# A change to a kernel

A Trainium2 kernel in raw Bass. Each change is traced through the code before it is run; then its result is given, and at the end why.

## The inputs

From the reference program:

~~~python
D_MODEL = 1024
BATCH = 1
SEQ = 2048
DEPTH = 1
DEC_BATCH = 1
DEC_SEQ = 32
PAST_LEN = 1024
CHUNK = 64
MIX_WIDTH = D_MODEL
SB_WIDTH = MIX_WIDTH // 2
SB_HEAD_DIM = 64
SB_HEADS = SB_WIDTH // SB_HEAD_DIM
POOL_WIDTH = MIX_WIDTH - SB_WIDTH
POOL_WINDOWS = (2, 4, 8, 16)
POOL_GROUPS = len(POOL_WINDOWS)
POOL_GC = POOL_WIDTH // POOL_GROUPS
POOL_HIST = max(POOL_WINDOWS) - 1
IN_WIDTH = 3 * SB_WIDTH + POOL_WIDTH
D_FF = -(-8 * D_MODEL // (3 * 256)) * 256
Q_BLOCK = 128
ALPHA = (2 * DEPTH) ** 0.25
BETA = (8 * DEPTH) ** -0.25
LN_EPS = 1e-5
kernel_name = "stickbreak_pool_hybrid_stream_step"
_drawn_inputs = setup_inputs
def setup_inputs(seed: int = 0) -> dict:
    key = jax.random.key(seed)
    ks = jax.random.split(key, 16)
    f32 = jnp.float32
    nrm = lambda k_, s: jax.random.normal(k_, s, f32)
    col_scale = jnp.concatenate([jnp.ones((2 * SB_WIDTH,), f32), jnp.full((SB_WIDTH,), BETA, f32),
                                 jnp.ones((POOL_WIDTH,), f32)])
    return {
        "x_prompt": nrm(ks[0], (BATCH, SEQ, D_MODEL)),
        "x_sample": nrm(ks[1], (DEC_BATCH, DEC_SEQ, D_MODEL)),
        "cache_k": nrm(ks[2], (DEC_BATCH, PAST_LEN, SB_HEADS, SB_HEAD_DIM)),
        "cache_v": nrm(ks[3], (DEC_BATCH, PAST_LEN, SB_HEADS, SB_HEAD_DIM)) * BETA,
        "state_pool": nrm(ks[4], (DEC_BATCH, POOL_HIST, POOL_WIDTH)),
        "w_in": nrm(ks[5], (D_MODEL, IN_WIDTH)) * (D_MODEL ** -0.5) * col_scale[None, :],
        "pool_w": nrm(ks[6], (POOL_GROUPS, POOL_GC, POOL_GC)) * (POOL_GC ** -0.5),
        "pool_scale": 1.0 + 0.02 * nrm(ks[7], (POOL_WIDTH,)),
        "w_out": nrm(ks[8], (MIX_WIDTH, D_MODEL)) * (MIX_WIDTH ** -0.5) * BETA,
        "ln1_g": 1.0 + 0.02 * nrm(ks[9], (D_MODEL,)),
        "ln1_b": 0.02 * nrm(ks[10], (D_MODEL,)),
        "w_gate": nrm(ks[11], (D_MODEL, D_FF)) * (D_MODEL ** -0.5),
        "w_up": nrm(ks[12], (D_MODEL, D_FF)) * (D_MODEL ** -0.5) * BETA,
        "w_down": nrm(ks[13], (D_FF, D_MODEL)) * (D_FF ** -0.5) * BETA,
        "ln2_g": 1.0 + 0.02 * nrm(ks[14], (D_MODEL,)),
        "ln2_b": 0.02 * nrm(ks[15], (D_MODEL,)),
    }
def setup_inputs(seed=0):
    import zlib
    import numpy as np
    out = dict(_drawn_inputs(seed))
    spreads = {}
    factors = {'cache_k': 20.968,
     'pool_scale': 22.05,
     'ln1_g': 2.813,
     'ln1_b': 2.873,
     'ln2_g': 8.238,
     'ln2_b': 8.231,
     'cache_v': 4.312}
    for name, (base, spread) in spreads.items():
        noise = np.random.default_rng([zlib.crc32(name.encode()), seed]).standard_normal(out[name].shape)
        drawn = base * np.exp(spread * noise) if base else spread * noise
        out[name] = __import__('jax').numpy.asarray(drawn.astype(out[name].dtype))
    for name, factor in factors.items():
        out[name] = (out[name] * factor).astype(out[name].dtype)
    return out
~~~

## The kernel

This version passes the check below. Parts that the changes do not touch are left out, as marked.

~~~python
import itertools
from collections import namedtuple
from contextlib import ExitStack, contextmanager
import concourse.bass as bass
from concourse import mybir
F32 = mybir.dt.float32
F32R = mybir.dt.float32r
ALU = mybir.AluOpType
ACT = mybir.ActivationFunctionType
P = 128
D = 1024
KD = D // P
SEQ = 2048
DEC = 32
# ... lines 15 to 20 left out
HD = 64
HC = SBW // P
WINDOWS = (2, 4, 8, 16)
HIST = 15
# ... lines 25 to 29 left out
BLOCKS = 4
BT = 4
BW = BT * P
# ... lines 33 to 49 left out
ITEMS = list_items()
N = len(ITEMS)
BASE = [next(n for n in range(N) if ITEMS[n].block == b) for b in range(BLOCKS)] + [N]
def r32(ap):
    return ap.bitcast(F32)
def build(nc, x_prompt, x_sample, cache_k, cache_v, state_pool, w_in, pool_w, pool_scale, w_out,
# ... lines 56 to 61 left out
    sp = state_pool.rearrange("a t c -> (a t) c")
# ... lines 63 to 79 left out
    def sem(n):
        used.append(nc.alloc_semaphore(name=n))
        return used[-1]
# ... lines 83 to 99 left out
    with top:
        passed = nc.alloc_semaphore(name="passed")
        bank = [top.enter_context(nc.psum_tensor(f"bank{i}", [P, 512], F32)) for i in range(8)]
# ... lines 103 to 108 left out
        with phase() as ctx:
            stream(nc, ctx, sem, sb, passed, bank, ident, ident_r, mask, mask_r, maskd_r, eps_t, qT_d, kT_d, kcT_d,
                   vp_d, vs_d, vc_d, mixT_d, xp, xs, ck, cv, sp, w_in, pool_w, pool_scale, w_out, ln1_g, ln1_b,
                   w_gate, w_up, w_down, ln2_g, ln2_b, yp, ys, kp_out, vp_out, ks_out, vs_out, pp_out, ps_out)
def stream(nc, ctx, sem, sb, passed, bank, ident, ident_r, mask, mask_r, maskd_r, eps_t, qT_d, kT_d, kcT_d, vp_d, vs_d, vc_d,
           mixT_d, xp, xs, ck, cv, state, w_in, pool_w, pool_scale, w_out, ln1_g, ln1_b, w_gate, w_up, w_down,
           ln2_g, ln2_b, yp, ys, kp_out, vp_out, ks_out, vs_out, pp_out, ps_out):
    XW = BW + DEC
# ... lines 117 to 123 left out
    ROOM = 67744
# ... lines 125 to 133 left out
        lo = sb(ctx, n, [P, *dims], F32R)
# ... lines 135 to 145 left out
    room_end = nc.sbuf_base
    at = [0]
    def piece(n, dims, dt=F32R, rows=P):
        size = 4
        for x in dims:
            size *= x
        size = -(-size // 32) * 32
        at[0] += size
        assert at[0] <= ROOM
        return nc.alloc_sbuf_tensor_at(n, [rows, *dims], dt, offset=room_end - ROOM + at[0] - size)
    def again(n, dims, dt, rows=P):
        size = 4
        for d in dims:
            size *= d
        return nc.alloc_sbuf_tensor_at(n, [rows, *dims], dt, offset=room_end - ROOM + at[0] - size)
    k_st = [piece(f"k_st{u}", (BW,)) for u in range(RK)]
    v_st = [piece(f"v_st{u}", (BT, P)) for u in range(RV)]
    q_st = [piece(f"q_st{u}", (2, BW)) for u in range(2)]
# ... lines 164 to 172 stand in the diff
    for u in range(2):
        hi, lo = piece(f"wo_hi{u}", (KD, QW)), piece(f"wo_lo{u}", (KD, QW))
        wo.append([hi, lo, again(f"wo_raw{u}", (KD, QW), F32)])
    low = nc.alloc_sbuf_tensor_at("low_rows", [P, D], F32, offset=room_end - ROOM)
    class Places:
        def __init__(self, start, size):
            self.at, self.end = start, start + size
        def tile(self, n, dims, dt=F32R, rows=P):
# ... lines 181 to 187 left out
    SEEN = HIST + 1
    S0 = SEEN + BW + SEEN
# ... lines 190 to 204 left out
    colu, lad, qk, col, vparts, d_parts, nat = ([x, y, y, y] for x, y in zip(
# ... lines 206 to 210 left out
    hist, rcount = first_room.tile("hist", (4, SEEN), F32), first_room.tile("rcount", (SEEN,), F32)
    pw = [weights_room.tile(f"pw{j}", (4, P)) for j in range(2)]
    pscale, halo = weights_room.tile("pscale", (4,), F32), weights_room.tile("halo", (4, SEEN), F32)
    KEY, POOLED, VALUE, QUERY = "kuvq"
    W_COLUMN = {QUERY: 0, KEY: 4, VALUE: 8, POOLED: 12}
    CHUNKS = [(kind, c) for c in range(4) for kind in (POOLED, KEY, VALUE)] + [(QUERY, c) for c in range(4)]
    PS = 64
    NP = BLOCKS * len(CHUNKS)
    def place(n):
        return (n // 16, *CHUNKS[n % 16])
    def done_slot(n):
# ... lines 222 to 227 stand in the diff
        return [(0, BW // 2), (BW // 2, BW // 2)] if m < 2 or m >= 14 else [(0, BW)]
    def work_of(b, s):
        if s < 8 or s >= PS - 8:
            e, part = (s % 8) // 2 % 2, (s % 8) // 4
            return (0 if s < 8 else 14) + e, part, range(4 * (s % 2), 4 * (s % 2) + 4)
# ... lines 233 to 250 left out
        b, kind, c = place(n)
# ... lines 252 to 267 left out
    def order_of(n, kind):
        b, k, c = place(n)
        assert k == kind
        return 4 * b + c
# ... lines 272 to 280 left out
    w_loaded = [sem(f"w_loaded{u}") for u in range(3)]
    x_in = [sem(f"x_in{t}") for t in range(BT + 1)]
    w_hi, w_lo, first_w_lo, p_done = sem("w_hi"), sem("w_lo"), sem("first_w_lo"), sem("p_done")
    p_evicted = [sem(f"p_evicted{u}") for u in range(2)]
    p_hi, p_vhi, p_vlo = sem("p_hi"), sem("p_vhi"), sem("p_vlo")
    nat_turned, nat_done = sem("nat_turned"), sem("nat_done")
# ... lines 287 to 293 stand in the diff
    kc_loaded, kc_turned, kc_hi, kc_lo, kc_stored = (sem(f"kc_{n}") for n in ("loaded", "turned", "hi", "lo", "stored"))
    vc_loaded, vc_hi, vc_lo, vc_stored = (sem(f"vc_{n}") for n in ("loaded", "hi", "lo", "stored"))
    k_loaded, v_loaded = ([sem(f"{n}_loaded{u}") for u in range(r)] for n, r in (("k", RK), ("v", RV)))
    q_loaded = [sem(f"q_loaded{u}") for u in range(2)]
# ... lines 298 to 305 stand in the diff
    bn, var, lnd, rs, centred, normed, shifted = (
        sem(f"n_{n}") for n in ("bn", "var", "ln", "rs", "centred", "normed", "shifted"))
    x_turned, x_hi, x_lo = (sem(f"x_{n}") for n in ("turned", "hi", "lo"))
    g_loaded = [sem(f"g_loaded{u}") for u in range(4)]
    d_loaded = [sem(f"d_loaded{u}") for u in range(2)]
    g_hi, g_lo, u_lo, d_hi, d_lo = (sem(n) for n in ("g_hi", "g_lo", "u_lo", "d_hi", "d_lo"))
    gate_up, sig, silu, prod, h_hi, h_lo, down, summed = (
        sem(f"f_{n}") for n in ("gate_up", "sig", "silu", "prod", "h_hi", "h_lo", "down", "sum"))
    y_stored, filled = sem("y_stored"), sem("filled")
    last_up, last_prod, last_hi, last_lo = (sem(f"last_{n}") for n in ("up", "prod", "hi", "lo"))
    folded = sem("folded")
    blank, made, cast = sem("c_blank"), sem("c_made"), sem("c_cast")
    gain_moved, end_normed, end_shifted = sem("end_gain"), sem("end_normed"), sem("end_shifted")
    GU_BANK, D_BANK, Z_BANK, T_BANK, O_BANK = 0, 2, 4, 6, 7
# ... lines 320 to 323 left out
    for n, it in enumerate(ITEMS):
# ... lines 325 to 334 left out
    def add_load(loads, ring, n, head, last_user, issues):
        j = len(loads)
        old = loads[j - ring] if j >= ring else None
        part = head % 4 if ITEMS[n].sample else 3
# ... lines 339 to 342 left out
    for n, it in enumerate(ITEMS):
# ... lines 344 to 349 left out
                q_of[it.group] = add_load(q_loads, 2, n, it.head, last, 4)
    macro_of_k = {j: n for n, js in k_of.items() for j in js}
# ... lines 352 to 360 stand in the diff
            return slice(0, it.width)
        return slice((u - it.macro) * P if it.first else 0, BW)
    def own_heads(ap):
        return bass.AP(ap.tensor, ap.offset, [ap.ap[0], [P + DEC, 4], [1, DEC]])
    def opens_group(u):
        it = ITEMS[u]
# ... lines 367 to 374 left out
        return next(g for g, (lo, hi) in enumerate(SEGMENTS) if lo <= n < hi)
# ... lines 376 to 383 left out
    LEAD, PIECES = 13, 10
    MIX_SUM, MIX_ADD = LEAD + 3, LEAD + 4
# ... lines 386 to 405 left out
        total, before = sum(weights), 0
# ... lines 407 to 430 left out
    with nc.Block() as block:
        @block.sync
        def _(sp):
            def load_k(j):
# ... lines 435 to 442 left out
                rows = slice(ld.head * HD, ld.head * HD + HD)
# ... lines 444 to 468 left out
            def load_q(j):
# ... lines 470 to 475 left out
                for x, half in ((0, 0), (0, 1), (1, 0), (1, 1)):
# ... lines 477 to 481 left out
                    else:
                        row = ld.head * HD
                        sp.dma_start(own_heads(r32(slot[s, x, 0:DEC])), r32(qT_d[j, row:row + 4 * HD, SEQ:TOK]).rearrange("(h d) t -> d h t", h=4))\
                          .then_inc(q_loaded[ld.slot], 16)
            def store_o(g):
                it = ITEMS[group_last[g]]
                sp.wait_ge(o_lo_done, g + 1)
# ... lines 489 to 499 stand in the diff
                    free = ld.freed_by + lag - (ld.parts_before is not None)
# ... lines 501 to 530 left out
            def load_parameters(which, b):
# ... lines 532 to 534 left out
                for dst, src in zip((gain, bias), (ln1_g, ln1_b) if which == 1 else (ln2_g, ln2_b)):
                    sp.dma_start(dst[:], src.rearrange("(a n) -> a n", a=1).broadcast_to([P, D])).then_inc(par_loaded, 16)
            def load_piece(b, x):
                if x in (0, 5):
                    load_wo(b, x // 5)
                else:
# ... lines 541 to 544 left out
                    if tiles_of(b) > BT and q == 3:
                        to = mixT[0][:, :, BW + j * DEC:XW + j * DEC]
                        sp.dma_start(r32(to), r32(src[:, :, SEQ:TOK])).then_inc(mixT_loaded, 16)
# ... lines 548 to 554 left out
            def load_wo(b, c):
                if c >= 2:
                    sp.wait_ge(m_sums, mix_count(b) + (c - 1) * tiles_of(b))
                sp.dma_start(wo[c % 2][2][:], w_out.rearrange("(k p) n -> p k n", p=P)[:, :, c * QW:(c + 1) * QW])\
# ... lines 559 to 572 stand in the diff
                    for x in range(m * PIECES // LEAD, (m + 1) * PIECES // LEAD):
                        load_piece(b, x)
                for c in (2, 3):
                    if m == MIX_SUM + (c - 1) * nt:
                        load_wo(b, c)
                if m == MIX_SUM + 4 * nt and b < BLOCKS - 1:
# ... lines 579 to 583 left out
            def load_gate(L):
# ... lines 585 to 588 left out
                elif L < 3:
                    sp.wait_ge(p_done, NP - 2 + L)
# ... lines 591 to 606 left out
            def store_y(b, t):
                sp.wait_ge(shifted, ln_tiles[ln_index(2, b)] + t + 1)
                dst = ys if t == BT else yp[b * BW + t * P:b * BW + (t + 1) * P, :]
                sp.dma_start(dst, tile(b, t)[rows_of(t), :]).then_inc(y_stored, 16)
# ... lines 611 to 633 left out
            def store_keys_or_queries(n):
                b, kind, c = place(n)
                sp.wait_ge(p_evicted[n % 2], n // 2 + 1)
                store_pair(n, kT_d if kind == KEY else qT_d, c * P)
            def store_pooled(n):
                sp.wait_ge(pooled_lo, order_of(n, POOLED) + 1)
                store_pair(n, mixT_d, SBW + place(n)[2] * P)
            def store_natural(n):
                b, kind, c = place(n)
                dst, dst_s = (kp_out, ks_out) if kind == KEY else (vp_out, vs_out)
# ... lines 644 to 648 left out
            def store_values(n):
                b, kind, c = place(n)
                sp.wait_ge(p_vlo, order_of(n, VALUE) + 1)
# ... lines 652 to 733 left out
            for b in range(BLOCKS):
# ... lines 735 to 762 left out
                if b < BLOCKS - 1:
                    for d in range(2 * BT):
                        background(next(slot))
# ... lines 766 to 768 left out
            for half in range(2):
                cols = slice(half * 512, half * 512 + 512)
# ... lines 771 to 777 stand in the diff
                it = ITEMS[n]
                z = bank[z_at[n]][:, 0:it.width]
# ... lines 780 to 816 left out
            def values(u, heads=(0,)):
# ... lines 818 to 820 left out
                if opens_group(u) and it.group and 0 in heads:
                    pe.wait_ge(o_low, it.group)
                    pe.wait_ge(o_high, it.group)
# ... lines 824 to 868 left out
            def mixing(b, m):
                j, nt = m - MIX_SUM, tiles_of(b)
# ... lines 871 to 874 left out
                if j == 0:
                    pe.wait_ge(mixT_loaded, 128 * (b + 1) + 32 * (nt > BT))
# ... lines 877 to 921 left out
            def product(b, s):
                m, part, ks = work_of(b, s)
                n = 16 * b + m
# ... lines 925 to 934 stand in the diff
                    pe.wait_ge(x_lo, x_before(b) + (2 if part == 0 else BT + (b == 0)))
                hi, lo, _ = gw[(n + 2) % 3]
                for k in ks:
                    for x, (weight, j) in enumerate(((hi, 0), (hi, 1), (lo, 0))):
                        y = pe.matmul(p_bank(b, n, slice(first, first + w)), weight[:, k, :], x1T[j][:, k, first:first + w],
                                      start=k == 0 and x == 0, stop=k == KD - 1 and x == 2)
                if part == len(parts) - 1 and ks.stop == KD:
                    y.then_inc(p_done, 1)
            def to_natural(n):
                b, kind, c = place(n)
                i = nat_use[n]
                pe.wait_ge(p_evicted[n % 2], n // 2 + 1)
# ... lines 947 to 953 left out
            def turn_tails(n):
# ... lines 955 to 961 stand in the diff
                else:
                    if c:
                        pe.wait_ge(pooled_lo, 4 * b + c)
                    pe.wait_ge(kc_lo, cached_before(b, done_slot(n) + 1 - PS * b))
                    pe.transpose(bank[D_BANK + 1][:, 0:P], colu[b][:, SEEN + BW - P:SEEN + BW], ident[:, :])\
                      .then_inc(tails_turned, 1)
            def pool_product(n):
                b, kind, c = place(n)
                i = order_of(n, POOLED)
                pe.wait_ge(d_lo_done, i + 1)
                if i:
                    pe.wait_ge(pooled_lo, i)
                if cached_before(b, done_slot(n) + 7 - PS * b):
                    pe.wait_ge(kc_lo, cached_before(b, done_slot(n) + 7 - PS * b))
# ... lines 976 to 1021 left out
            def first_gate_and_up(i):
# ... lines 1023 to 1025 left out
                if i % 2 == 0 and half == 0:
                    pe.wait_ge((g_lo, u_lo)[g], 1)
                    pe.wait_ge(p_evicted[g], NP // 2)
# ... lines 1029 to 1122 left out
        def _(act):
            def attention(g, s):
                lo, hi = SEGMENTS[g]
                u = lo + s - AT_V - 1
# ... lines 1127 to 1137 stand in the diff
                    cols = columns(u)
                    act.wait_ge(turn_done, u + 1)
                    if u >= 2:
                        act.wait_ge(av_done, u - 1)
                    act.activation(aT[u % 2][0][:, cols], bank[t_at[u]][:, cols], ACT.Copy).then_inc(aT_hi, 1)
# ... lines 1143 to 1151 left out
                    act.activation(z, z, ACT.Sigmoid, scale=-1.0).then_inc(rest_done, 1)
                u = lo + s - AT_V - 2
# ... lines 1154 to 1160 stand in the diff
                reciprocal_root(i, tiles, op)
            def reciprocal_root(i, tiles, op):
# ... lines 1163 to 1168 left out
            def norm(i, t, op):
# ... lines 1170 to 1172 left out
                act.activation(x, x, ACT.Copy, scale=rstd[:, t:t + 1]).then_inc(normed, 1)
            def mixing(b, m):
                nt = tiles_of(b)
                for c in range(4):
                    if m == (LEAD, LEAD + 1, MIX_SUM + 2 * nt - 1, MIX_SUM + 3 * nt - 1)[c]:
                        act.wait_ge(wo_loaded[c % 2], 16 * (2 * b + c // 2 + 1))
                        hi, _, raw = wo[c % 2]
                        act.activation(hi[:], raw[:], ACT.Copy).then_inc(wo_hi, 1)
# ... lines 1181 to 1196 left out
            def gate_hi(L):
                act.wait_ge(g_loaded[L % 4], 16 * (L // 4 + 1))
                act.activation(gw[L % 4][0][:], gw[L % 4][2][:], ACT.Copy).then_inc(g_hi, 1)
            def down_hi(pair, e):
                act.wait_ge(d_loaded[e], 16 * (pair + 1))
                act.activation(dw[e][0][:], dw[e][2][:], ACT.Copy).then_inc(d_hi, 1)
# ... lines 1203 to 1216 left out
            def hidden_hi(b, p, e):
# ... lines 1218 to 1220 left out
                act.activation(hT[e][0][:, 0:w], hT[e][2][:, 0:w], ACT.Copy).then_inc(h_hi, 1)
# ... lines 1222 to 1228 left out
            def weights_hi(n):
                act.wait_ge(w_loaded[(n + 2) % 3], 16 * (n // 3 + 1))
                hi, _, raw = gw[(n + 2) % 3]
                act.activation(hi[:], raw[:], ACT.Copy).then_inc(w_hi, 1)
# ... lines 1233 to 1245 left out
            def evict(n):
# ... lines 1247 to 1251 left out
                elif kind == QUERY:
                    pair_hi(n, HD ** -0.5).then_inc(p_hi, 1)
                elif kind == VALUE:
                    whole(n).then_inc(p_evicted[n % 2], 1)
                else:
# ... lines 1257 to 1264 left out
                    m.then_inc(p_evicted[n % 2], 1)
            def values_hi(n):
                b, kind, c = place(n)
                act.wait_ge(nat_turned, nat_use[n] + 1)
                if order_of(n, VALUE):
                    act.wait_ge(v_stored, v_stored_before(order_of(n, VALUE)))
# ... lines 1271 to 1311 left out
            for b in range(BLOCKS):
                for s in range(PS):
# ... lines 1314 to 1317 left out
                    if s == 0 and b == 0:
                        weights_hi(1)
                    if s == 1 and b == 0:
                        for t in (2, 3, BT):
                            turned_hi(t, px_bank(0, t), t)
                        weights_hi(2)
                    if s in (PS - 4, PS - 2):
# ... lines 1325 to 1332 stand in the diff
                        differences_hi(done_at[S - 5])
                    if (b, s - 1) in KC_AT:
                        cached_keys_hi(KC_AT.index((b, s - 1)))
                    if S - 8 in done_at and place(done_at[S - 8])[1] == POOLED:
# ... lines 1337 to 1339 left out
            evict(NP - 1)
            gate_hi(1)
            turned_hi(XP + 2, D_BANK, 2)
            for b in range(BLOCKS):
# ... lines 1344 to 1392 left out
                else:
                    for n, (first, w) in enumerate(chunks(b)):
# ... lines 1395 to 1399 left out
                        act.activation(hT[1][0][:, cols], hT[1][2][:, cols], ACT.Copy).then_inc((last_hi, h_hi)[n], 1)
# ... lines 1401 to 1403 left out
            for half in range(2):
                act.activation(bank[Z_BANK + half][:], gain[:, half * 512:half * 512 + 512], ACT.Copy).then_inc(gain_moved, 1)
# ... lines 1406 to 1411 left out
            for half in range(2):
                x = acc_s[:, half * 512:half * 512 + 512]
                act.wait_ge(centred, ln_tiles[last] + BT + 1)
                act.activation(x, x, ACT.Copy, scale=rstd[:, BT:BT + 1]).then_inc(end_normed, 1)
        @block.vector
        def _(dve):
            def attention(g, s):
                lo, hi = SEGMENTS[g]
                u = lo + s - AT_V - 1
# ... lines 1421 to 1435 stand in the diff
                    dve.wait_ge(aT_hi, u + 1)
                    dve.tensor_tensor(aT[u % 2][1][:, cols], bank[t_at[u]][:, cols], r32(aT[u % 2][0][:, cols]),
                                      ALU.subtract).then_inc(aT_lo, 1)
# ... lines 1439 to 1447 left out
                                           ALU.mult, ALU.max).then_inc(left_done, 1)
                u = lo + s - AT_V - 2
# ... lines 1450 to 1456 stand in the diff
                for half in range(2):
                    m = dve.bn_stats(stats[:, t, half, :], tile(b, t)[:, half * 512:half * 512 + 512])
                m.then_inc(bn, 1)
                dve.wait_ge(bn, x + 1)
                dve.sem_inc(passed, 1)
                dve.bn_aggr(mv[:, t, :], stats[:, t, :, :].rearrange("p a b -> p (a b)")).then_inc(var, 1)
            def centre(i, t):
# ... lines 1464 to 1467 left out
                dve.scalar_tensor_tensor(x, x, mv[:, t, 0:1], gain[:], ALU.subtract, ALU.mult).then_inc(centred, 1)
            def fold(done):
                dve.tensor_copy(low[SAMPLE_ROWS, :], acc_s[LOW_ROWS, :]).then_inc(folded, 1)
                dve.wait_ge(folded, done + 1)
            def add_fold(done):
                dve.tensor_tensor(acc_s[SAMPLE_ROWS, :], acc_s[SAMPLE_ROWS, :], low[SAMPLE_ROWS, :], ALU.add).then_inc(folded, 1)
                dve.wait_ge(folded, done + 2)
# ... lines 1475 to 1481 stand in the diff
                j = m - MIX_ADD
                if 0 <= j < 4 * nt:
                    c, t = divmod(j, nt)
                    if j == 0:
                        dve.wait_ge(x_loaded, 16 * (BT * (b + 1) + (nt > BT)))
                    dve.wait_ge(m_sums, mix_count(b) + j + 1)
                    x = tile(b, t)[:, c * QW:(c + 1) * QW]
                    dve.scalar_tensor_tensor(x, x, ALPHA, bank[Z_BANK + j % 2][:, 0:QW], ALU.mult, ALU.add)\
# ... lines 1490 to 1492 left out
                if 0 <= t < BT:
                    dve.wait_ge(m_added, mix_count(b) + 3 * nt + t + 1)
# ... lines 1495 to 1497 left out
                if nt > BT:
                    if t == BT:
                        dve.wait_ge(m_added, mix_count(b) + 4 * nt)
# ... lines 1501 to 1559 left out
            def weights_lo(n):
                dve.wait_ge(w_hi, n + 1)
                hi, lo, raw = gw[(n + 2) % 3]
                dve.tensor_tensor(lo[:], raw[:], r32(hi[:]), ALU.subtract).then_inc(first_w_lo, 1)
            def pair_lo(n):
# ... lines 1565 to 1573 left out
                m.then_inc(p_evicted[n % 2], 1)
            def values_lo(n):
                b, kind, c = place(n)
                dve.wait_ge(p_vhi, order_of(n, VALUE) + 1)
# ... lines 1578 to 1592 left out
            links = itertools.count(1)
            def link(m):
                m.then_inc(u_link, 1)
                dve.wait_ge(u_link, next(links))
# ... lines 1597 to 1615 stand in the diff
                    if b == 0:
                        few = WINDOWS[c] - 1
                        link(m)
                        link(dve.tensor_tensor(d[:, 0:few], src[:, SEEN:SEEN + few], rcount[:, 0:few], ALU.mult))
                        m = dve.tensor_tensor(d[:, 0:few], d[:, 0:few], here[:, SEEN:SEEN + few], ALU.subtract)
                    m.then_inc(d_made, 1)
            def differences_lo(n):
                b, kind, c = place(n)
                w = S0 + DEC - SEEN if b == 0 else BW
                dve.wait_ge(d_hi_done, order_of(n, POOLED) + 1)
                dve.tensor_tensor(d_parts[b][1][:], lad[b][(c + 1) % 2][:, 0:w], r32(d_parts[b][0][:]), ALU.subtract)\
                   .then_inc(d_lo_done, 1)
            def tails(b, c):
# ... lines 1629 to 1633 left out
                if b == 0:
                    dve.tensor_copy(tails_first[:], bank[O_BANK][0:DEC, 0:P]).then_inc(tails_done, 1)
                else:
                    dve.tensor_copy(gain[:, 0:P], bank[D_BANK + 1][:, 0:P]).then_inc(tails_done, 1)
            def pool_lo(n):
                b, kind, c = place(n)
                u = pair_of(n)
                dve.wait_ge(pooled_hi, order_of(n, POOLED) + 1)
# ... lines 1642 to 1648 left out
            def cached_keys_lo(t):
                dve.wait_ge(kc_hi, t + 1)
                dve.tensor_tensor(kparts[:, 1, :, :].rearrange("p c n -> p (c n)"), bank[D_BANK + 1][:],
                                  r32(kparts[:, 0, :, :].rearrange("p c n -> p (c n)")), ALU.subtract).then_inc(kc_lo, 1)
            def turned_lo(done, at, t):
                dve.wait_ge(x_hi, done + 1)
                cols = cols_of(t) if t < BT else slice(BW, XW)
                for q in range(2):
                    src = bank[at + q][:, :].rearrange("p (k n) -> p k n", k=4)
                    to = (slice(None), slice(4 * q, 4 * q + 4), cols)
# ... lines 1659 to 1666 left out
            for h in range(4):
                s = slice(DEC * h, DEC * h + DEC)
                dve.tensor_copy(maskd_r[s, 0:DEC], mask[s, s]).then_inc(cast, 1)
            dve.memset(zero_t[:], 0.0).then_inc(filled, 1)
            dve.memset(acc_s[:], 0.0).then_inc(filled, 1)
# ... lines 1672 to 1678 stand in the diff
            turned_lo(1, px_bank(0, 1), 1)
            for b in range(BLOCKS):
                for s in range(PS):
                    S = PS * b + s
                    background(next(slot))
# ... lines 1684 to 1691 left out
                    if S == 6:
                        for k in range(2):
                            dve.wait_ge(pre_loaded[1], 16)
                            if k == 0:
                                link(dve.tensor_copy(pw[0][:], pw_raw[:]))
                            else:
                                link(dve.tensor_tensor(pw[1][:], pw_raw[:], r32(pw[0][:]), ALU.subtract))
# ... lines 1699 to 1709 stand in the diff
                    if S - 2 in done_at and place(done_at[S - 2])[1] == POOLED and b in (0, BLOCKS - 1):
                        tails(b, place(done_at[S - 2])[2])
# ... lines 1712 to 1811 left out
            for half in range(2):
                x = acc_s[:, half * 512:half * 512 + 512]
                dve.wait_ge(end_normed, half + 1)
                dve.tensor_tensor(x, x, bias[:, half * 512:half * 512 + 512], ALU.add).then_inc(end_shifted, 1)
        @block.gpsimd
        def _(pool):
# ... lines 1818 to 1853 left out
            def affine(i, t):
# ... lines 1855 to 1858 left out
                if t < BT:
                    pool.tensor_tensor(x, x, bias[:], ALU.add).then_inc(shifted, 1)
                else:
                    pool.wait_ge(shifted, done)
                    pool.tensor_tensor(x[SAMPLE_ROWS, :], x[SAMPLE_ROWS, :], bias[SAMPLE_ROWS, :], ALU.add).then_inc(shifted, 1)
# ... lines 1864 to 1873 left out
            def up_lo(L):
                pool.wait_ge(g_hi, L + 1)
                pool.tensor_tensor(gw[L % 4][1][:], gw[L % 4][2][:], r32(gw[L % 4][0][:]), ALU.subtract).then_inc(u_lo, 1)
            def down_lo(pair, e):
                pool.wait_ge(d_hi, 2 * pair + e + 1)
                pool.tensor_tensor(dw[e][1][:], dw[e][2][:], r32(dw[e][0][:]), ALU.subtract).then_inc(d_lo, 1)
            def background(slot):
                for kind, b, s in due.get(slot, ()):
                    (attention, mixing)[kind](b, s)
            def weights_lo(n):
# ... lines 1884 to 1889 stand in the diff
                pool.wait_ge(kc_stored, 32 * (t + 1))
                pool.tensor_copy(vparts_c[:, :, 0, :], src).then_inc(vc_hi, 1)
                pool.wait_ge(vc_hi, t + 1)
                pool.tensor_tensor(vparts_c[:, :, 1, :], src, r32(vparts_c[:, :, 0, :]), ALU.subtract).then_inc(vc_lo, 1)
# ... lines 1894 to 1901 left out
            slot = itertools.count()
            for b in range(BLOCKS):
# ... lines 1904 to 1911 stand in the diff
            for b in range(BLOCKS):
                for p in range(PAIRS):
                    pair = PAIRS * b + p
                    for i in range(4):
                        background(next(slot))
# ... lines 1917 to 1946 left out
def kernel(**inputs):
# ... lines 1948 to 1953 left out
    for name in _INS:
        a = _np.ascontiguousarray(inputs[name])
        arrays[f"in_{name}_dram"] = a
        args.append(nc.dram_tensor(f"in_{name}_dram", a.shape, _mybir.dt.from_np(a.dtype), kind="ExternalInput").ap())
    for i, shape in enumerate(_OUTS):
        args.append(nc.dram_tensor(f"out_{i}_dram", shape, _mybir.dt.float32, kind="ExternalOutput").ap())
# ... lines 1960 to 1962 left out
~~~

## The check

Each version is built for the chip and then run in the instruction-level simulator with its race detector on. The run must end, and the outputs must be finite and agree with the reference within bounds. A version can fail by a data race, a semaphore race, a deadlock, NaN or inf, wrong values, a read of memory that it has not written, or a refusal by the build. The simulator fills memory that was never written with NaN and refuses most reads of bytes that still belong to an earlier tile.

## Change 1, to the kernel above

~~~diff
--- before.py
+++ after.py
@@ -164,9 +164,11 @@
     beta = [piece(f"beta{u}", (BW,), F32) for u in range(RB)]
     left = [piece(f"left{u}", (BW + 8,), F32) for u in range(RL)]
     aT = [[piece(f"aT{u}{j}", (BW,)) for j in range(2)] for u in range(2)]
-    o_hi, o_lo = piece("o_hi", (BW,), F32R, HD), piece("o_lo", (BW,), F32R, HD)
-    o_t = again("o_t", (BW,), F32, HD)
-    o_top = nc.alloc_sbuf_tensor_at("o_top", [HD, BW], F32, offset=room_end - ROOM + at[0] - 8 * BW)
+    o_hi, o_lo = piece("o_hi", (BW,)), piece("o_lo", (BW,))
+    o_t = again("o_t", (BW,), F32)
+    o_top = nc.alloc_sbuf_tensor_at("o_top", [P, BW], F32, offset=room_end - ROOM + at[0] - 8 * BW)
+    def rows_for(g):
+        return slice(0, HD) if g % 2 == 0 else slice(HD, P)
     at[0] = 0
     mixT = [piece(f"mixT{j}", (KD, w)) for j, w in enumerate((XW + DEC, BW))]
     wo = []
@@ -222,6 +224,11 @@
         m = n % 16
         return PS * (n // 16) + (6 + 2 * m if m < 2 else 62 + 2 * (m - 14) if m >= 14 else 4 * m + 4)
     done_at = {done_slot(n): n for n in range(NP)}
+    split_at = {done_slot(n) + (2 if n % 16 == 14 else 3): n + 3 for n in range(NP - 3)}
+    def by_vector(n):
+        return n < 3 or n % 16 == 1
+    def split_count(n):
+        return sum(by_vector(x) == by_vector(n) for x in range(n + 1))
     def parts_of(b, m):
         if b == 0:
             return [(0, BW // 2), (BW // 2, BW // 2 + DEC)]
@@ -287,7 +294,7 @@
     u_link, d_made, d_hi_done, d_lo_done = (sem(f"u_{n}") for n in ("link", "d", "d_hi", "d_lo"))
     pooled, pooled_hi, pooled_lo = sem("pooled"), sem("pooled_hi"), sem("pooled_lo")
     tails_turned, tails_done, hist_turned = sem("tails_turned"), sem("tails_done"), sem("hist_turned")
-    hist_done = sem("hist_done")
+    hist_done, ladder_link, ladder_done = sem("hist_done"), sem("ladder_link"), sem("ladder_done")
     pre_loaded, pre_done = [sem(f"pre_loaded{k}") for k in range(3)], sem("pre_done")
     parts_stored = [sem(f"parts_stored{u}") for u in range(2)]
     nat_stored, v_stored, tails_stored = sem("nat_stored"), sem("v_stored"), sem("tails_stored")
@@ -298,8 +305,8 @@
     q_zeroed, z_parts, av_parts = sem("q_zeroed"), sem("z_parts"), sem("av_parts")
     z_done, beta_done, rest_done, left_done, carry_done, a_done, turn_done, aT_hi, aT_lo, av_done = (
         sem(f"a_{n}") for n in ("z", "beta", "rest", "left", "carry", "a", "turn", "aT_hi", "aT_lo", "av"))
-    o_low, o_high, o_sum, o_hi_done, o_lo_done, o_stored = (
-        sem(f"o_{n}") for n in ("low", "high", "sum", "hi", "lo", "stored"))
+    o_low, o_high, o_sum, o_hi_done, o_lo_done = (sem(f"o_{n}") for n in ("low", "high", "sum", "hi", "lo"))
+    o_stored = [sem(f"o_stored{u}") for u in range(2)]
     mixT_loaded, x_loaded, par_loaded = sem("mixT_loaded"), sem("x_loaded"), sem("par_loaded")
     wo_loaded = [sem(f"wo_loaded{u}") for u in range(2)]
     wo_hi, wo_lo, m_sums, m_added = (sem(n) for n in ("wo_hi", "wo_lo", "m_sums", "m_added"))
@@ -352,9 +359,6 @@
     macro_of_v = {j: n for n, js in v_of.items() for j in js}
     macro_of_q = {j: next(n for n in range(N) if ITEMS[n].group == g) for g, j in q_of.items()}
     group_last = {it.group: n for n, it in enumerate(ITEMS)}
-    o_issues = [0]
-    for g in sorted(group_last):
-        o_issues.append(o_issues[-1] + 2)
     def columns(u):
         it = ITEMS[u]
         if it.sample:
@@ -489,11 +493,11 @@
                 for j, part in enumerate((o_hi, o_lo)):
                     if it.sample:
                         dst = mixT_d[j, it.head * HD:(it.head + 4) * HD, SEQ:TOK].rearrange("(h d) t -> d h t", h=4)
-                        src = part[:, 0:4 * DEC].rearrange("d (h t) -> d h t", h=4)
+                        src = part[rows_for(g), 0:4 * DEC].rearrange("d (h t) -> d h t", h=4)
                     else:
                         dst = mixT_d[j, it.head * HD:(it.head + 1) * HD, it.block * BW:(it.block + 1) * BW]
-                        src = part[:, :]
-                    sp.dma_start(r32(dst), r32(src)).then_inc(o_stored, 16)
+                        src = part[rows_for(g), :]
+                    sp.dma_start(r32(dst), r32(src)).then_inc(o_stored[g % 2], 16)
             def step_of(ld, lag, wanted):
                 free = 0
                 if ld.freed_by is not None:
@@ -559,14 +563,15 @@
                   .then_inc(wo_loaded[c % 2], 16)
             def mixing(b, m):
                 nt = tiles_of(b)
-                t = m - 11
-                if 0 <= t < BT:
+                t = (m - 5) // 3 if b == 0 else m - 11
+                if 0 <= t < BT and (b or m % 3 == 2):
                     if b == 0:
                         sp.wait_ge(x_turned, x_before(3))
                     load_x(b, t)
                 if m == 0:
                     groups = max(it.group for it in ITEMS if it.block == b) + 1
-                    sp.wait_ge(o_stored, 16 * o_issues[groups])
+                    for u in range(2):
+                        sp.wait_ge(o_stored[u], 32 * ((groups + 1 - u) // 2))
                 if m == LEAD:
                     load_parameters(1, b)
                 if m < LEAD:
@@ -771,7 +776,8 @@
                 sp.wait_ge(end_shifted, half + 1)
                 sp.dma_start(ys[:, cols], acc_s[SAMPLE_ROWS, cols]).then_inc(y_stored, 16)
             sp.wait_ge(y_stored, 16 * (BT * BLOCKS + 2))
-            sp.wait_ge(o_stored, 16 * o_issues[-1])
+            for u in range(2):
+                sp.wait_ge(o_stored[u], 32 * ((len(group_last) + 1 - u) // 2))
         @block.tensor
         def _(pe):
             def scores(n, heads):
@@ -925,10 +931,7 @@
                 parts = parts_of(b, m)
                 first, w = parts[part]
                 if part == 0 and ks.start == 0:
-                    if n < 3:
-                        pe.wait_ge(first_w_lo, n + 1)
-                    else:
-                        pe.wait_ge(w_lo, n - 2)
+                    pe.wait_ge(first_w_lo if by_vector(n) else w_lo, split_count(n))
                     if n >= 2:
                         pe.wait_ge(p_evicted[n % 2], n // 2)
                 if m < 2 and ks.start == 0 and len(parts) == 2:
@@ -955,7 +958,7 @@
                 b, kind, c = place(n)
                 pe.wait_ge(p_evicted[n % 2], n // 2 + 1)
                 if b == 0:
-                    pe.wait_ge(hist_done, 1)
+                    pe.wait_ge(hist_done, 2)
                     if c:
                         pe.wait_ge(pooled_lo, c)
                     pe.transpose(bank[O_BANK][0:DEC, 0:P], colu[0][:, S0:S0 + DEC], ident[:, :]).then_inc(tails_turned, 1)
@@ -1127,11 +1130,12 @@
                 if lo <= u < hi and closes_group(u):
                     og = ITEMS[u].group
                     act.wait_ge(av_done, u + 1)
-                    if og:
-                        act.wait_ge(o_stored, 16 * o_issues[og])
-                    to, src = o_t[:, :], bank[O_BANK][HD:P, :]
+                    rows = rows_for(og)
+                    if og > 1:
+                        act.wait_ge(o_stored[og % 2], 32 * (og // 2))
+                    to, src = o_t[rows, :], bank[O_BANK][HD:P, :]
                     if ITEMS[u].sample:
-                        to, src = o_t[:, 0:P].rearrange("d (h t) -> d h t", h=4), own_heads(bank[O_BANK][HD:P, 0:DEC])
+                        to, src = o_t[rows, 0:P].rearrange("d (h t) -> d h t", h=4), own_heads(bank[O_BANK][HD:P, 0:DEC])
                     act.activation(to, src, ACT.Copy).then_inc(o_low, 1)
                 u = lo + s - AT_HI
                 if lo <= u < hi:
@@ -1154,7 +1158,7 @@
                 if lo <= u < hi and closes_group(u):
                     og, w = ITEMS[u].group, P if ITEMS[u].sample else BW
                     act.wait_ge(o_sum, og + 1)
-                    act.activation(o_hi[:, 0:w], o_t[:, 0:w], ACT.Copy).then_inc(o_hi_done, 1)
+                    act.activation(o_hi[rows_for(og), 0:w], o_t[rows_for(og), 0:w], ACT.Copy).then_inc(o_hi_done, 1)
             def deviation(i, tiles, op):
                 act.wait_ge(var, ln_tiles[i] + tiles.stop)
                 act.preload_act_table_set("natural_log_exp_and_others")
@@ -1325,8 +1329,8 @@
                         turned_hi(x_before(b + 1) + (s - PS + 4) // 2, D_BANK, (s - PS + 4) // 2)
                     if S in done_at:
                         evict(done_at[S])
-                    if S - 3 in done_at and done_at[S - 3] + 3 < NP:
-                        weights_hi(done_at[S - 3] + 3)
+                    if S in split_at:
+                        weights_hi(split_at[S])
                     if S - 4 in done_at and place(done_at[S - 4])[1] == VALUE:
                         values_hi(done_at[S - 4])
                     if S - 5 in done_at and place(done_at[S - 5])[1] == POOLED:
@@ -1421,15 +1425,16 @@
                 if lo <= u < hi and closes_group(u):
                     og, w = ITEMS[u].group, P if ITEMS[u].sample else BW
                     dve.wait_ge(av_done, u + 1)
-                    if og:
-                        dve.wait_ge(o_stored, 16 * o_issues[og])
-                    to, src = o_top[:, :], bank[O_BANK][0:HD, :]
+                    rows = rows_for(og)
+                    if og > 1:
+                        dve.wait_ge(o_stored[og % 2], 32 * (og // 2))
+                    to, src = o_top[rows, :], bank[O_BANK][0:HD, :]
                     if ITEMS[u].sample:
-                        to, src = o_top[:, 0:P].rearrange("d (h t) -> d h t", h=4), own_heads(bank[O_BANK][0:HD, 0:DEC])
+                        to, src = o_top[rows, 0:P].rearrange("d (h t) -> d h t", h=4), own_heads(bank[O_BANK][0:HD, 0:DEC])
                     dve.tensor_copy(to, src).then_inc(o_high, 1)
                     dve.wait_ge(o_high, og + 1)
                     dve.wait_ge(o_low, og + 1)
-                    dve.tensor_tensor(o_t[:, 0:w], o_top[:, 0:w], o_t[:, 0:w], ALU.add).then_inc(o_sum, 1)
+                    dve.tensor_tensor(o_t[rows, 0:w], o_top[rows, 0:w], o_t[rows, 0:w], ALU.add).then_inc(o_sum, 1)
                 u = lo + s - AT_HI
                 if lo <= u < hi:
                     cols = columns(u)
@@ -1450,7 +1455,8 @@
                 if lo <= u < hi and closes_group(u):
                     og, w = ITEMS[u].group, P if ITEMS[u].sample else BW
                     dve.wait_ge(o_hi_done, og + 1)
-                    dve.tensor_tensor(o_lo[:, 0:w], o_t[:, 0:w], r32(o_hi[:, 0:w]), ALU.subtract)\
+                    rows = rows_for(og)
+                    dve.tensor_tensor(o_lo[rows, 0:w], o_t[rows, 0:w], r32(o_hi[rows, 0:w]), ALU.subtract)\
                        .then_inc(o_lo_done, 1)
             def statistics(i, t):
                 b, x = LN[i][1], ln_tiles[i] + t
@@ -1475,7 +1481,7 @@
             def mixing(b, m):
                 nt = tiles_of(b)
                 for c in range(4):
-                    if m == (LEAD, LEAD + 1, MIX_SUM + 2 * nt - 1, MIX_SUM + 3 * nt - 1)[c]:
+                    if m == (LEAD + 1, LEAD + 2, MIX_SUM + 2 * nt - 1, MIX_SUM + 3 * nt - 1)[c]:
                         dve.wait_ge(wo_hi, 4 * b + c + 1)
                         hi, lo, raw = wo[c % 2]
                         dve.tensor_tensor(lo[:], raw[:], r32(hi[:]), ALU.subtract).then_inc(wo_lo, 1)
@@ -1597,19 +1603,8 @@
             def difference_step(n, x):
                 b, kind, c = place(n)
                 here, end = colu[b], S0 + DEC if b == 0 else SEEN + BW
-                if x == 0:
-                    if b == 0:
-                        link(dve.tensor_copy(here[:, S0 - SEEN:S0], hist[:, c, :]))
-                    else:
-                        link(dve.tensor_copy(here[:, 0:SEEN], halo[:, c, :]))
-                    dve.wait_ge(p_evicted[n % 2], n // 2 + 1)
-                    if b < BLOCKS - 1:
-                        link(dve.tensor_copy(halo[:, c, :], here[:, BW:SEEN + BW]))
-                if x <= c:
-                    back, dst, src = 1 << x, lad[b][x % 2], lad[b][(x + 1) % 2] if x else here
-                    link(dve.tensor_tensor(dst[:, 2 * back - 1:end], src[:, 2 * back - 1:end],
-                                           src[:, back - 1:end - back], ALU.add))
                 if x == c + 1:
+                    dve.wait_ge(ladder_done, order_of(n, POOLED) + 1)
                     src, d = lad[b][c % 2], lad[b][(c + 1) % 2]
                     m = dve.scalar_tensor_tensor(d[:, 0:end - SEEN], src[:, SEEN:end], 1.0 / WINDOWS[c], here[:, SEEN:end],
                                                  ALU.mult, ALU.subtract)
@@ -1672,7 +1667,7 @@
             dve.wait_ge(filled, 2)
             for t in range(SEEN):
                 dve.memset(rcount[:, t:t + 1], 1.0 / (t + 1))
-            dve.memset(colu[0][:, 0:SEEN], 0.0)
+            dve.memset(colu[0][:, 0:SEEN], 0.0).then_inc(hist_done, 1)
             slot = itertools.count()
             weights_lo(0)
             turned_lo(0, px_bank(0, 0), 0)
@@ -1699,11 +1694,13 @@
                         dve.wait_ge(hist_turned, 1)
                         dve.tensor_copy(hist[:], bank[O_BANK][:, 0:4 * DEC].rearrange("p (g n) -> p g n", g=4)[:, :, 0:SEEN])\
                            .then_inc(hist_done, 1)
-                        dve.wait_ge(hist_done, 1)
+                        dve.wait_ge(hist_done, 2)
                     if s in (PS - 4, PS - 2):
                         turned_lo(x_before(b + 1) + (s - PS + 4) // 2, D_BANK, (s - PS + 4) // 2)
                     if S in done_at and place(done_at[S])[1] in (KEY, QUERY):
                         pair_lo(done_at[S])
+                    if S in split_at and by_vector(split_at[S]):
+                        weights_lo(split_at[S])
                     for x in range(5):
                         if S - x in done_at and place(done_at[S - x])[1] == POOLED:
                             difference_step(done_at[S - x], x)
@@ -1884,6 +1881,30 @@
                 pool.wait_ge(w_hi, n + 1)
                 hi, lo, raw = gw[(n + 2) % 3]
                 pool.tensor_tensor(lo[:], raw[:], r32(hi[:]), ALU.subtract).then_inc(w_lo, 1)
+            links = itertools.count(1)
+            def link(m):
+                m.then_inc(ladder_link, 1)
+                pool.wait_ge(ladder_link, next(links))
+            def ladder_step(n, x):
+                b, kind, c = place(n)
+                here, end = colu[b], S0 + DEC if b == 0 else SEEN + BW
+                if x == 0:
+                    if order_of(n, POOLED):
+                        pool.wait_ge(d_lo_done, order_of(n, POOLED))
+                    if b == 0:
+                        pool.wait_ge(hist_done, 2)
+                        link(pool.tensor_copy(here[:, S0 - SEEN:S0], hist[:, c, :]))
+                    else:
+                        link(pool.tensor_copy(here[:, 0:SEEN], halo[:, c, :]))
+                    pool.wait_ge(p_evicted[n % 2], n // 2 + 1)
+                    if b < BLOCKS - 1:
+                        link(pool.tensor_copy(halo[:, c, :], here[:, BW:SEEN + BW]))
+                if x <= c:
+                    back, dst, src = 1 << x, lad[b][x % 2], lad[b][(x + 1) % 2] if x else here
+                    link(pool.tensor_tensor(dst[:, 2 * back - 1:end], src[:, 2 * back - 1:end],
+                                            src[:, back - 1:end - back], ALU.add))
+                if x == c:
+                    pool.sem_inc(ladder_done, 1)
             def cached_values(t):
                 src = vin[:, :].rearrange("p (h d) -> p h d", h=HEADS)
                 pool.wait_ge(vc_loaded, 16 * (t + 1))
@@ -1904,8 +1925,11 @@
                 for s in range(PS):
                     S = PS * b + s
                     background(next(slot))
-                    if S - 3 in done_at and done_at[S - 3] + 3 < NP:
-                        weights_lo(done_at[S - 3] + 3)
+                    if S in split_at and not by_vector(split_at[S]):
+                        weights_lo(split_at[S])
+                    for x in range(4):
+                        if S - x in done_at and place(done_at[S - x])[1] == POOLED:
+                            ladder_step(done_at[S - x], x)
                     if (b, s - 5) in KC_AT:
                         cached_values(KC_AT.index((b, s - 5)))
             up_lo(1)
~~~

### Trace

**Step 1. The diff, hunk by hunk.**
- `o_hi`, `o_lo`, `o_t`, `o_top` grow from HD to P rows. `rows_for(g)` picks rows 0:64 or 64:128.
- `split_at`, `by_vector` and `split_count` are new.
- Semaphores: `ladder_link` and `ladder_done` are new; `o_stored` becomes two. `o_issues` goes.
- `store_o` reads `part[rows_for(g)]` and increments `o_stored[g % 2]`.
- SP `mixing`: block 0 loads x at other values of m, and the m == 0 wait is split in two. The final wait on SP is split too.
- PE `product` waits by `split_count`; `turn_tails` waits `hist_done` 2.
- Act: closing copies by parity, `weights_hi` by `split_at`.
- DVE: closing group by parity, the first two `wo` low parts of each block one mixing step later, ladder removed, memset increments `hist_done`, weights 17, 33, 49 split there.
- Pool: `ladder_step` is added; `weights_lo` runs only when not `by_vector`.

**Step 2. Space and aliases of the output parts.** `piece` sizes come from `dims`, not rows, so `at[0]` does not move. `o_hi` and `o_lo` take 2048 bytes each. `o_t` is `again`, so it lies on `o_lo`; `o_top` at minus 8*BW = 4096 lies on `o_hi`. Can group g+1 damage group g? Group 0 uses rows 0:64 and group 1 rows 64:128, so only g+2 meets g.

**Step 3. Counts of `o_stored`.** Each group gives 2 DMAs, 32, to its parity.
- Groups 0 and 1: no wait, nothing earlier in those rows.
- Group 2: `o_stored[0]` >= 32, group 0's stores. Group 3: `o_stored[1]` >= 32, group 1's.
- Group 7: 32 * 3 = 96, groups 1, 3, 5.

The wait asks for the full total, and a third group of that parity cannot have issued, so a partial DMA count cannot stand in. For mixing, `32 * ((groups + 1 - u) // 2)` with 8 groups gives 128 and 128; an odd 9 gives 160 and 128. The final wait has the same form.

**Step 4. One group's chain.** Act writes `o_t[rows]`, DVE writes `o_top[rows]`, then DVE waits `o_high` and `o_low` and adds. Act overwrites `o_top`'s bytes through `o_hi` after `o_sum`, and DVE writes `o_lo` over `o_t` in place after `o_hi_done`. The SBUF inputs of the add both start at partition 64 for an odd group: one quadrant, so the Vector hang condition in the Trainium skill ("VectorE: DVE Perf Modes") is absent. PSUM reads stay on rows 0:64 for DVE and 64:128 for Act, different quadrants. The sample rearrangement keeps 64 rows and 128 columns on both sides.

**Step 5. Does mixing overlay live rows?** Weights for `w_out` reuse this room across all partitions. SP waits both parities at m == 0, before any `load_piece`, so rows 64:128 are covered. The way back, from mixing to the next block's attention, lies in left-out lines; no wait guarding it is removed in the diff.

**Step 6. Block 0 x loads.** m = 5, 8, 11, 14 give t = 0, 1, 2, 3; m = 6 fails `m % 3 == 2`. Four loads, once each, and DVE first waits `x_loaded` at m = 17. Could the earlier overwrite hit x that is still being transposed? `sp.wait_ge(x_turned, x_before(3))` stands before each load. Could SP block itself six mixing steps sooner? That depends on where m = 5 falls, and the slot table is left out. This stays open as a small risk.

**Step 7. `split_at`.** Within a block, done slots are 6, 8, 12, 16, ..., 56, 62, 64, so split slots are 9, 11, 15, ..., 59, 64, 67. No two keys collide; the next block starts at 73. Weight 3 is split at 9 and used at 12. Weight 17 comes from n = 14 at S = 64, and its product starts at s = 2, S = 66. Weight 18 is split at 67 and used at 72. The last, 63, comes from n = 60 at 192 + 52 + 3 = 247, inside the loop.

**Step 8. Counts by engine.** `first_w_lo` reaches 3 for weights 0 to 2, then 17 makes 4, 33 makes 5 and 49 makes 6. `w_lo` gives weight 3 → 1, 16 → 14, 18 → 15. `split_count` gives exactly these, and each semaphore is incremented by one engine in order. At S = 64 Act does `evict(15)` and `weights_hi(17)`; DVE does `pair_lo(15)` and then `weights_lo(17)`, which waits `w_hi` 18. `w_hi` stays in order because Act issues 16 at 59 and 17 at 64. No cycle appears.

**Step 9. `hist_done`.** DVE's memset of `colu[0][:, 0:SEEN]` gives 1 and the hist copy gives 2. Every printed waiter asks for 2: PE tails, DVE, Pool. So Pool sees the zeros and hist.

**Step 10. Ladder, first trip.** n = 0, c = 0, S = 6. Pool waits `hist_done` 2 and copies hist to columns 528:544, while Act's evict fills 16:528 and 544:576, so there is no overlap. After `p_evicted[0]` >= 1 it copies the halo and sums into `lad[0][0]`. DVE at S = 7 waits `ladder_done` 1. Does the sequencer-side `pool.sem_inc` run ahead of the data? The Trainium skill ("PSUM — Partial Sum Buffer") warns that such an increment is no completion signal. Here `link` has just waited on `ladder_link`, attached to the last `tensor_tensor`, so the data has landed. The same waits cover the Q7 cores.

**Step 11. Ladder, later trips.** n = 9, c = 3: Pool at 40 to 43, DVE at 44 with `ladder_done` 4. Could Pool overwrite `lad` while d is being read? It waits `d_lo_done` >= order first; `differences_lo` itself waits `d_hi_done`, so both readers have finished. For n = 16 it waits 4, reads halo, which Pool wrote and linked, and writes columns 0:16 beside Act's 16:528. n = 57 has b = 3 and skips the halo write, with end 528. DVE's reads of `here` follow `p_evicted` through Pool. Evict's guard against overwriting `colu` is left out; any guard on the difference or later covers Pool, since the difference follows the ladder.

**Step 12. New cycles.** DVE at slot T needs Pool at slot T-1 or earlier. Pool needs Act's evict at its slot and DVE's earlier `d_lo_done`. `cached_values` comes after the ladder in the slot and waits for stores of keys turned five slots before. All printed edges point to the same or an earlier slot. All ladder operands are SBUF F32, legal on GpSimd.

**Step 13. `wo` low parts.** The first two run at m = 14 and 15, after Act's 13 and 14, and the first sum is at 16. `wo_lo` stays in order.

**Step 14. Weighing.** No fault follows from the printed lines. The riskiest new access is Pool writing `lad` and `colu` in the ladder, formerly done by DVE; `pool.wait_ge(d_lo_done, order_of(n, POOLED))` and `ladder_done` close it. What remains is hidden: room overlays for blocks 1 to 3, and the slot of block 0's earlier x loads. The forecast is a pass.

Verdict before the run: it passes the check (chance of passing: 80 in 100).

### Result

The version passed the check. It also gave the right result on a Trainium2 chip.

## Why change 1 passed

A near version failed with a semaphore race:

~~~text
SemaphoreRace: Activation (I-20117) waits for semaphore $180 o_stored >= 96, which can be met by SP (I-431) (incremented it to 80), SP (I-432) (incremented it to 96) and also by SP (I-455) (incremented it to 112), SP (I-456) (incremented it to 128): on hardware the wait may pass after either.
~~~

From that version to this one (the hunks that bear on the fault; 3 others are left out):

~~~diff
--- before.py
+++ after.py
@@ -306,6 +306,6 @@
     z_done, beta_done, rest_done, left_done, carry_done, a_done, turn_done, aT_hi, aT_lo, av_done = (
         sem(f"a_{n}") for n in ("z", "beta", "rest", "left", "carry", "a", "turn", "aT_hi", "aT_lo", "av"))
-    o_low, o_high, o_sum, o_hi_done, o_lo_done, o_stored = (
-        sem(f"o_{n}") for n in ("low", "high", "sum", "hi", "lo", "stored"))
+    o_low, o_high, o_sum, o_hi_done, o_lo_done = (sem(f"o_{n}") for n in ("low", "high", "sum", "hi", "lo"))
+    o_stored = [sem(f"o_stored{u}") for u in range(2)]
     mixT_loaded, x_loaded, par_loaded = sem("mixT_loaded"), sem("x_loaded"), sem("par_loaded")
     wo_loaded = [sem(f"wo_loaded{u}") for u in range(2)]
@@ -501,5 +498,5 @@
                         dst = mixT_d[j, it.head * HD:(it.head + 1) * HD, it.block * BW:(it.block + 1) * BW]
                         src = part[rows_for(g), :]
-                    sp.dma_start(r32(dst), r32(src)).then_inc(o_stored, 16)
+                    sp.dma_start(r32(dst), r32(src)).then_inc(o_stored[g % 2], 16)
             def step_of(ld, lag, wanted):
                 free = 0
@@ -1134,5 +1133,5 @@
                     rows = rows_for(og)
                     if og > 1:
-                        act.wait_ge(o_stored, 16 * o_issues[og - 1])
+                        act.wait_ge(o_stored[og % 2], 32 * (og // 2))
                     to, src = o_t[rows, :], bank[O_BANK][HD:P, :]
                     if ITEMS[u].sample:
@@ -1429,5 +1428,5 @@
                     rows = rows_for(og)
                     if og > 1:
-                        dve.wait_ge(o_stored, 16 * o_issues[og - 1])
+                        dve.wait_ge(o_stored[og % 2], 32 * (og // 2))
                     to, src = o_top[rows, :], bank[O_BANK][0:HD, :]
                     if ITEMS[u].sample:
~~~

The place that could most easily break is the reuse of output rows while the previous group's stores may still be in flight. In the near version both parities shared one semaphore. Act's `act.wait_ge(o_stored, 16 * o_issues[og - 1])` asks for 32 * (og - 1), so the 96 in the message means og = 4, with groups 0 to 2 stored. By then group 3's stores can have been issued; the message's increments to 112 and 128 fit them. The message says either pair can meet the wait.

The Trainium skill's DMA page gives the rule: one DMA's increments come from up to 16 engines separately, completion is not in issue order, and DMAs in flight on one semaphore can fill each other's count. Group 2's rows could therefore still be being read.

Now `.then_inc(o_stored[g % 2], 16)` keeps group 3 on `o_stored[1]`. Group 4 waits `act.wait_ge(o_stored[og % 2], 32 * (og // 2))`, 64 on `o_stored[0]`: exactly groups 0 and 2. Group 4's own stores need `sp.wait_ge(o_lo_done, g + 1)`, which follows this wait. DVE's wait has the same form. The kernel before the change waited for the total of all groups issued, so nothing later could fill it.

The trace in hindsight. Step 3 decided it: it gave each parity its own count and saw that a wait for the full total excludes partial increments. One sentence there is false as a general reason: "a third group of that parity cannot have issued". For group 7 the wait of 96 covers groups 1, 3 and 5, so the third has issued; the group that cannot have issued is the waiting group itself, held by `o_lo_done`. Steps 5, 6 and 11 rested partly on left-out lines: the return from mixing to attention, the slot of block 0's m = 5, and evict's guard on `colu`. The simulator pass settles those doubts for its rules, and the chip run gave the right result.

To carry over. When a buffer reused after DMA stores is split into two halves so that the next group's stores may overlap, check that every increment a wait does not count is ordered after that wait or after the increments it counts. Giving each half its own completion semaphore, with each wait asking for everything issued on it so far, is one way to get this.
